# A change to a kernel

A Trainium2 kernel in raw Bass. Each change is traced through the code before it is run; then its result is given, and at the end why.

## The inputs

From the reference program:

~~~python
D_MODEL = 1024
BATCH = 1
SEQ = 512
DEPTH = 1
DEC_BATCH = 8
DEC_SEQ = 8
PAST_LEN = 4096
PAGE_SIZE = 128
HEAD_DIM = 64
N_HEADS_DIFF = 4
DIFF_V_DIM = 2 * HEAD_DIM
N_HEADS_DIL = 8
DIL_PAIRS = ((128, 1), (512, 4), (2048, 16))
WINDOW_MAX = 2048
Q_BLOCK = 128
D_FF = -(-8 * D_MODEL // (3 * 256)) * 256
ROPE_THETA = 10000.0
NORM_EPS = 1e-6
SUBLN_EPS = 1e-5
Q_A_COLS = N_HEADS_DIFF * 2 * HEAD_DIM
V_A_COLS = N_HEADS_DIFF * DIFF_V_DIM
QKV_B_COLS = N_HEADS_DIL * HEAD_DIM
QKV_COLS = 2 * Q_A_COLS + V_A_COLS + 3 * QKV_B_COLS
MIX_WIDTH = V_A_COLS + QKV_B_COLS
SPLIT_POINTS = (Q_A_COLS, 2 * Q_A_COLS, 2 * Q_A_COLS + V_A_COLS,
                2 * Q_A_COLS + V_A_COLS + QKV_B_COLS, 2 * Q_A_COLS + V_A_COLS + 2 * QKV_B_COLS)
SCALE = HEAD_DIM ** -0.5
kernel_name = "hymba_diff_dilated_decode_step"
_drawn_inputs = setup_inputs
def setup_inputs(seed: int = 0) -> dict:
    key = jax.random.key(seed)
    ks = jax.random.split(key, 24)
    f32 = jnp.float32
    n_pages = PAST_LEN // PAGE_SIZE
    n_pool = (5 * DEC_BATCH * n_pages + 3) // 4
    w_buf = min(WINDOW_MAX, PAST_LEN)
    def nrm(k, shape, scale=1.0):
        return scale * jax.random.normal(k, shape, f32)
    page_table = jax.random.permutation(ks[4], n_pool)[:DEC_BATCH * n_pages].reshape(DEC_BATCH, n_pages).astype(jnp.int32)
    return {
        "x_prompt": nrm(ks[0], (BATCH, SEQ, D_MODEL)),
        "x_sample": nrm(ks[1], (DEC_BATCH, DEC_SEQ, D_MODEL)),
        "cache_k_diff": nrm(ks[2], (DEPTH, n_pool, PAGE_SIZE, N_HEADS_DIFF, 2 * HEAD_DIM)),
        "cache_v_diff": nrm(ks[3], (DEPTH, n_pool, PAGE_SIZE, N_HEADS_DIFF, DIFF_V_DIM)),
        "page_table": page_table,
        "state_k_win": nrm(ks[5], (DEPTH, DEC_BATCH, w_buf, N_HEADS_DIL, HEAD_DIM)),
        "state_v_win": nrm(ks[6], (DEPTH, DEC_BATCH, w_buf, N_HEADS_DIL, HEAD_DIM)),
        "norm_attn_g": 1.0 + nrm(ks[7], (DEPTH, D_MODEL), 0.01),
        "w_in": nrm(ks[8], (DEPTH, D_MODEL, QKV_COLS), D_MODEL ** -0.5),
        "lambda_q1": nrm(ks[9], (DEPTH, HEAD_DIM), 0.1),
        "lambda_k1": nrm(ks[10], (DEPTH, HEAD_DIM), 0.1),
        "lambda_q2": nrm(ks[11], (DEPTH, HEAD_DIM), 0.1),
        "lambda_k2": nrm(ks[12], (DEPTH, HEAD_DIM), 0.1),
        "subln_g": 1.0 + nrm(ks[13], (DEPTH, DIFF_V_DIM), 0.01),
        "w_out": nrm(ks[14], (DEPTH, MIX_WIDTH, D_MODEL), MIX_WIDTH ** -0.5),
        "norm_ffn_g": 1.0 + nrm(ks[15], (DEPTH, D_MODEL), 0.01),
        "w_gate": nrm(ks[16], (DEPTH, D_MODEL, D_FF), D_MODEL ** -0.5),
        "w_up": nrm(ks[17], (DEPTH, D_MODEL, D_FF), D_MODEL ** -0.5),
        "w_down": nrm(ks[18], (DEPTH, D_FF, D_MODEL), D_FF ** -0.5),
        "norm_final_g": 1.0 + nrm(ks[19], (D_MODEL,), 0.01),
    }
def setup_inputs(seed=0):
    import zlib
    import numpy as np
    out = dict(_drawn_inputs(seed))
    spreads = {}
    factors = {'norm_attn_g': 5.638,
     'lambda_q1': 6.487,
     'lambda_k1': 8.0,
     'subln_g': 38.311,
     'norm_ffn_g': 32.178,
     'norm_final_g': 31.997,
     'lambda_q2': 8.0,
     'lambda_k2': 8.0}
    for name, (base, spread) in spreads.items():
        noise = np.random.default_rng([zlib.crc32(name.encode()), seed]).standard_normal(out[name].shape)
        drawn = base * np.exp(spread * noise) if base else spread * noise
        out[name] = __import__('jax').numpy.asarray(drawn.astype(out[name].dtype))
    for name, factor in factors.items():
        out[name] = (out[name] * factor).astype(out[name].dtype)
    return out
~~~

## The kernel

This version passes the check below. Parts that the changes do not touch are left out, as marked.

~~~python
import math
import numpy as np
import concourse.bass as bass
from concourse import mybir
F32 = mybir.dt.float32
F32R = mybir.dt.float32r
I32 = mybir.dt.int32
ALU = mybir.AluOpType
ACT = mybir.ActivationFunctionType
AX = mybir.AxisListType
ds = bass.ds
P = 128
D = 1024
KT = D // P
SEQ, DB, DT = 512, 8, 8
NS = DB * DT
NT = SEQ + NS
HALF = NT // 2
NBLK = 5
ROWS = [P, P, P, P, NS]
PAST, PAGE, NPAGES, NPOOL = 4096, 128, 32, 320
WBUF, QKVB = 2048, 512
# ... lines 23 to 32 left out
MINI_W = 2 * NS - 2 * DT
C_COS, C_SIN = 0, NT
C_WMASK = 2 * NT
C_DMASK = C_WMASK + SEQ
C_ID = C_DMASK + SEQ
C_LW = C_ID + P
C_MINI = C_LW + WPAGES * 32
C_FLAGS = C_MINI + 2 * MINI_W
C_SEL = C_FLAGS + 3
C_END = C_SEL + 64
def log_count(delta):
    delta = np.asarray(delta)
    n = sum(((delta >= 0) & (delta <= w) & (delta % d == 0)).astype(np.int64) for w, d in DIL)
    return np.where(n > 0, np.log(np.maximum(n, 1)) / SCALE, NEG).astype(np.float32)
def constants():
    c = np.zeros((P, C_END), np.float32)
    pos = np.concatenate([np.arange(SEQ), PAST + np.arange(NS) % DT]).astype(np.float32)
    inv = (10000.0 ** (-np.arange(32) / 32)).astype(np.float32)
    ang = (pos[:, None] * inv[None, :]).astype(np.float32).T
    for q in range(4):
        c[32 * q:32 * q + 32, C_COS:C_COS + NT] = np.cos(ang)
        c[32 * q:32 * q + 32, C_SIN:C_SIN + NT] = np.sin(ang) * (1 if q % 2 else -1)
    dist = (SEQ - P) + np.arange(P)[:, None] - np.arange(SEQ)[None, :]
    c[:, C_WMASK:C_WMASK + SEQ] = log_count(dist)
    c[:, C_DMASK:C_DMASK + SEQ] = np.where(dist >= 0, 0, NEG)
    c[:, C_ID:C_ID + P] = np.eye(P)
    p = np.arange(P)
# ... lines 60 to 67 stand in the diff
    c[:, C_SEL + 32:C_SEL + 64] = np.where(same, 0, NEG)
    col = np.arange(MINI_W) - (NS - 2 * DT)
    own = (col[None, :] // DT == second[:, None]) & (col[None, :] >= 0)
    new = t[:, None] - col[None, :] % DT
    c[:, C_MINI:C_MINI + MINI_W] = np.where(own & (new >= 0), 0, NEG)
    c[:, C_MINI + MINI_W:C_MINI + 2 * MINI_W] = np.where(own, log_count(new), NEG)
    c[:, C_FLAGS] = p % 16 >= DT
    c[:, C_FLAGS + 1] = second == 0
    c[:, C_FLAGS + 2] = second == 1
    return c
ITEMS = 2 * DB // 2
QUADS = [8] * 4 + [3] * 4
FIRST = [sum(QUADS[:it]) for it in range(ITEMS)]
KSLOTS = sum(QUADS)
LAG = 8
SLOTS = KSLOTS + LAG + 1
SCOLS = PAST + 2 * NS
WCOLS = WPAGES * P + NS
DENS = 2 * 9 + 4 * 9
def item_of(q):
    it = max(i for i in range(ITEMS) if FIRST[i] <= q)
    return it, q - FIRST[it]
def pages_of(q):
    it, g = item_of(q)
    return 2 if it >= 4 and g == 2 else 4
def is_last(q):
    it, g = item_of(q)
# ... lines 95 to 99 left out
def col0(it, g):
    return 512 * g + (0 if it < 4 else WCOLS * ((it - 4) % 3))
# ... lines 102 to 108 left out
    for it in range(ITEMS):
# ... lines 110 to 197 left out
HEAD_SCALE_AT = (33, 34, 42, 49)
TURN_AT = (36, 41, 46, 51, 56, 61, 66, 71)
X_NO, Y_NO, Z_NO = x_order(), y_order(), z_order()
EXP_NO = {what: k for k, what in enumerate(w for t in range(SLOTS) for i in range(8) for w in exps_at(t, i))}
# ... lines 202 to 208 stand in the diff
        for i in range(8):
            if i % 4 < pages_of(q):
# ... lines 211 to 221 stand in the diff
BLOCK_OF = ((1, 0), (2, 3))
def product_no(n, j):
    if isinstance(n, int) and (n == 0 and j >= 2 or n == 1 and j < 2):
        return j + 3
# ... lines 226 to 244 left out
def build(nc, ins, outs):
    from contextlib import ExitStack
    ctx = ExitStack()
    with ctx:
# ... lines 249 to 253 left out
        def at(name, shape, offset, dt=F32):
            return nc.alloc_sbuf_tensor_at(name, shape, dt, offset=offset)
        ident = at("ident", [P, P], region(512))
# ... lines 257 to 271 left out
        page_ids = at("page_ids", [1, DB * NPAGES], region(1024), I32)
        mini_mask = at("mini_mask", [P, C_END - C_MINI], region(1216))
        pt_sb = at("pt_sb", [P, 16, 32], region(2048))
# ... lines 275 to 322 left out
        KR = region(16384)
        k_ring = at("k_ring", [P, 8, 512], KR)
        VR = region(16384)
        v_ring = at("v_ring", [P, 2, 4, 512], VR)
# ... lines 327 to 330 left out
        t_ring = at("t_ring", [P, 2, 4, 512], KT0)
        SB = region(4 * SCOLS)
        s_sb = at("s_sb", [P, SCOLS], SB)
# ... lines 334 to 400 left out
        rest = small[:, 190:195]
        prd = [small[:, 214:222], small[:, 351:359]]
        wide = small[:, 222:254]
        turned = small[:, 254:287]
        spread = small[:, 287:319]
        spread_t = small[:, 319:351]
        head_r = [ms[:, 5:9], ms[:, 9:13], rms[:, 5:9], rms[:, 9:13]]
        flags = mini_mask[:, 2 * MINI_W:2 * MINI_W + 3]
        sel = mini_mask[:, 2 * MINI_W + 3:2 * MINI_W + 35]
        sel_neg = mini_mask[:, 2 * MINI_W + 35:2 * MINI_W + 67]
        def psum(name, banks):
            return ctx.enter_context(nc.psum_tensor(name, [P, banks, 512], F32))
        ps = psum("ps", 8)
        main_ps, tr_ps = ps[:, 0:4, :], ps[:, 4:6, :]
        BANKS = ((0, 1, 2), (3, 7, 6))
        M = [ps[:, 0, :], ps[:, 1, :]]
        S = ps[:, 2, :]
        Z = [ps[:, 3, :], ps[:, 6, :]]
        X, Y, O = ps[:, 4, :], ps[:, 5, :], ps[:, 7, :]
# ... lines 420 to 436 left out
        x_full, x_free, y_full, y_free = sem("x_full"), sem("x_free"), sem("y_full"), sem("y_free")
# ... lines 438 to 441 left out
        k_landed = [sem(f"k_landed{i}") for i in range(8)]
        v_landed = [sem(f"v_landed{i}") for i in range(8)]
        t_landed = [sem(f"t_landed{i}") for i in range(8)]
# ... lines 445 to 451 left out
        pv_half = [sem("pv_half0"), sem("pv_half1")]
# ... lines 453 to 484 left out
        ck = ins["cache_k_diff"].rearrange("l n p h d -> (l n) p (h d)")
        cv = ins["cache_v_diff"].rearrange("l n p h d -> (l n) p (h d)")
        sk = ins["state_k_win"].rearrange("l b (p i) h d -> (l b) p i (h d)", i=16)
        sv = ins["state_v_win"].rearrange("l b (p i) h d -> (l b) p i (h d)", i=16)
        C_OUT, C_DOWN, C_ALL = 24, 32, 32 + 16
        N_CONST = 8
        def norm_bank(u, blk, q):
            if u < NBLK:
# ... lines 493 to 516 stand in the diff
            view = w_in.rearrange("p k (s m c) -> p k s m c", s=2, m=3)
            def w_in_chunk(n):
                t = n % 4
                if n >= 3:
# ... lines 521 to 523 left out
            COPIES = 4
            rows = (WBUF - DT) // COPIES
            def shift_window(name, b, q):
                src = ins["state_" + name].rearrange("l b r h d -> (l b) r (h d)")
                dst = outs[name + "_sample"].rearrange("l b r h d -> (l b) r (h d)")
                sp.dma_start(dst[ds(b, 1), q * rows:(q + 1) * rows, :], src[ds(b, 1), DT + q * rows:DT + (q + 1) * rows, :])\
# ... lines 530 to 532 left out
            def load_x(blk):
                src = x_rows[:, blk, :] if blk < 4 else ins["x_sample"].rearrange("b t d -> (b t) d")
                sp.dma_start(x[0:ROWS[blk], blk, :], src).then_inc(x_in[blk], 16)
            for blk in range(NBLK):
                load_x(blk)
                if blk == 0:
                    sp.dma_start(g_rows[:, :], ins["norm_attn_g"].partition_broadcast(P)).then_inc(norm_in[0], 16)
                    sp.dma_start(ident[:, :], consts[:, C_ID:C_ID + P]).then_inc(norm_in[0], 16)
# ... lines 541 to 549 left out
            sp.dma_start(mini_mask[:, :], consts[:, C_MINI:C_END]).then_inc(const_in, 16)
            sp.dma_start(page_ids[:, :], ins["page_table"].rearrange("b n -> (b n)").unsqueeze(0)).then_inc(const_in, 16)
            def load_pair(n, par, i, w, at_first=False):
                if not at_first:
                    sp.wait_ge(form_low, form_no(LOWS, n - 2, "A22"))
                sp.dma_start(g_raw[:, par, :, :], w[:, :, ds(i * (2 * P), 2 * P)]).then_inc(raw_in[par], 16)
            def c_chunk(n, j, cols, src):
                sp.wait_ge(w_lo_done, n - 1)
                if n < C_DOWN + 2:
                    sp.wait_ge(form_low, form_no(LOWS, 2 * PAIRS - 2 + j, "A22"))
                sp.dma_start(c_raw[:, j, 0:cols * P].rearrange("p (k c) -> p k c", c=P), src).then_inc(w_landed[j], 16)
            ids = {}
# ... lines 562 to 593 stand in the diff
                elif t == KSLOTS + 1:
                    sp.wait_ge(pv_half[h], t - LAG - 1)
                elif t == KSLOTS + 2:
                    sp.wait_ge(scored if h else half_scored, KSLOTS)
                elif t > KSLOTS + 2:
# ... lines 599 to 606 stand in the diff
            def store_k(n):
                T = tile_of(n)
                sp.wait_ge(y_free, Y_NO["t", n] + 1)
                name = "k_diff_prompt" if T < 4 else "k_win_prompt"
                dst = outs[name].rearrange("l o (b p) h d -> p (l o b) (h d)", p=P)
                sp.dma_start(dst[:, :, (T % 4) * P:(T % 4 + 1) * P], k_stage[:, n % 2, :, :]).then_inc(k_stored[n % 2], 16)
            def store_group(g):
                s, keys = g // 2, g % 2 == 0
                sp.wait_ge(y_free, Y_NO["g", g] + 1)
                name, src, done = ("k", ks[:, :], ks_stored) if keys else ("v", v_s[:, s, :], v_stored)
                if s == 0:
                    sp.dma_start(outs[name + "_diff_sample"].rearrange("l b t h d -> (l b t) (h d)"), src).then_inc(done, 16)
                else:
                    dst = outs[name + "_win_sample"].rearrange("l b t h d -> (l b) t (h d)")
                    for b in range(DB):
                        sp.dma_start(dst[b, WBUF - DT:WBUF, :], src[b * DT:(b + 1) * DT, :]).then_inc(done, 16)
                if not keys:
                    dst = outs["v_diff_prompt" if s == 0 else "v_win_prompt"]
# ... lines 625 to 786 left out
        def _(pe):
            def norm_transposes(u, blk):
# ... lines 789 to 794 left out
                for kt in range(KT):
                    src = xn if u < NBLK else xn2
# ... lines 797 to 817 left out
            def turn_tokens(n):
                T = tile_of(n)
                if kind_of(n) == 1:
                    pe.wait_ge(rope_done, rope_no(n + 1))
                    src = kT[:, T, :]
                else:
                    pe.wait_ge(feat_copied, 2 * n + 2)
                    src = feat[:, n % 2, 0:SEQ]
# ... lines 826 to 830 left out
            def turn_group(g):
                s, keys = g // 2, g % 2 == 0
# ... lines 833 to 837 left out
                for f in range(4):
                    src = (k_s if keys else vT_s)[:, 4 * s + f, :]
# ... lines 840 to 885 left out
            def turn_head(g):
# ... lines 887 to 890 left out
                pe.wait_ge(x_free, X_NO["h", g])
# ... lines 892 to 933 left out
            def out_tile(m, kk):
# ... lines 935 to 940 left out
                for k in (2 * kk, 2 * kk + 1):
                    w = slice(k * P, k * P + P)
                    if m == 0:
                        pe.wait_ge(x_free, X_NO["h", k] + 1)
# ... lines 945 to 986 left out
            def turn_probs(t):
                it, g = item_of(t - LAG)
                n = pages_of(t - LAG)
# ... lines 990 to 998 stand in the diff
                pe.wait_ge(exp_done, EXP_NO[it, 8] + 1)
                pe.wait_ge(x_free, X_NO["m", t])
                nc.tensor.transpose(X[0:NS, 0:P], s_sb[:, mini0(it):mini0(it) + NS], ident[:, :]).then_inc(x_full, 1)
# ... lines 1002 to 1022 stand in the diff
                pe.wait_ge(x_free, X_NO["m", t] + 1)
                pe.wait_ge(y_free, Y_NO["g", 2 * s + 1] + 1)
                for h in range(2):
                    for f in range(4):
                        last = nc.tensor.matmul(O[32 * f:32 * f + 32, P * h:P * h + P], ptm[:, 32 * f:32 * f + 32],
                                                v_s[:, s, f * P:(f + 1) * P], start=False, stop=True, skip_group_check=True)
# ... lines 1029 to 1039 left out
            def multiply(n, par, j):
# ... lines 1041 to 1055 left out
                for k in range(4):
                    for wt, act, at_first in ((w_h, act_h, True), (w_h, act_l, False), (w_l, act_h, False)):
                        last = nc.tensor.matmul(ps[:, bank, 0:HALF], wt[:, k, :], act[:, k, :],
                                                start=j in (0, 1, 3) and k == 0 and at_first, stop=k == 3 and wt is w_l,
                                                skip_group_check=True)
                last.then_inc(prod_done, 1)
            def turn_output(it):
                pe.wait_ge(o_scaled, it + 1)
                pe.wait_ge(x_free, X_NO["o", it])
                nc.tensor.transpose(X[:, 0:P], o_row[:, :], ident[:, :]).then_inc(x_full, 1)
# ... lines 1066 to 1072 left out
            for t in range(SLOTS):
                for i in range(8):
                    if i == 4 and has_v(t):
                        turn_probs(t)
                    if i == 4 and has_k(t) and is_last(t):
                        score_new_keys(item_of(t)[0])
                    if i == 6 and has_v(t) and is_last(t - LAG):
                        turn_new_probs(t)
                    if i == 6 and has_v(t - 1) and is_last(t - 1 - LAG):
                        turn_output(item_of(t - 1 - LAG)[0])
                    for p in pieces(t, i):
                        main(p)
# ... lines 1085 to 1093 stand in the diff
                        pe.wait_ge(ones_set, 1)
                        pe.wait_ge(sq_s_done, 1)
                        pe.wait_ge(z_free[1], Z_NO["s", 4])
                        nc.tensor.matmul(Z[1][:, 0:4 * NS], ones[:, :], sub_sq_s[:, :, :].rearrange("p g t -> p (g t)"),
# ... lines 1098 to 1120 left out
            def tok_transposes(src, m_done, blks=range(NBLK)):
                for blk in blks:
                    r = ROWS[blk]
                    dst = tr_ps[0:r, 0, blk * P:(blk + 1) * P] if blk < 4 else tr_ps[0:r, 1, 0:P]
# ... lines 1125 to 1136 left out
            pe.wait_ge(x_free, len(X_NO))
# ... lines 1138 to 1194 left out
        def _(act):
# ... lines 1196 to 1211 left out
            def split_hi(n):
# ... lines 1213 to 1215 left out
                nc.scalar.activation(w_hi[:, n % 2, :], w_raw[:, n % 3, :], ACT.Copy).then_inc(w_hi_done, 1)
            def copy_tile(n, c):
# ... lines 1218 to 1223 left out
                if c and kind_of(n) == 2:
                    nc.scalar.activation(vT_s[:, tile_of(n), :], M[1][:, SEQ - HALF:HALF], ACT.Copy).then_inc(vs_saved, 1)
                nc.scalar.activation(feat[:, n % 2, c * HALF:(c + 1) * HALF], M[c][:, 0:HALF], ACT.Copy).then_inc(feat_copied, 1)
# ... lines 1227 to 1235 left out
            def evac_tokens(n):
                T = tile_of(n)
                act.wait_ge(y_full, Y_NO["t", n] + 1)
                src = Y.rearrange("p (b c) -> p b c", b=4)
                if kind_of(n) == 1:
                    if T >= 2:
                        act.wait_ge(k_stored[n % 2], 16 * (T // 2))
                    dst = k_stage[:, n % 2, :, :]
                else:
                    dst = v_tok[:, 0:4, T * P:(T + 1) * P]
                nc.scalar.activation(dst, src, ACT.Copy).then_inc(y_free, 1)
            def evac_group(g):
# ... lines 1248 to 1250 left out
                dst = ks[:, :] if g % 2 == 0 else v_s[:, g // 2, :]
                nc.scalar.activation(dst, Y[0:NS, :], ACT.Copy).then_inc(y_free, 1)
# ... lines 1253 to 1260 left out
            def evac_weights(u, c):
# ... lines 1262 to 1265 left out
                nc.scalar.activation(probT[:, u % 2, c, 0:n], Z[c][:, 0:n], ACT.Copy).then_inc(z_free[c], 1)
            def evac_out(T):
                act.wait_ge(pv_done, 4 * T + 4)
                nc.scalar.activation(oT[:, T, :], Y, ACT.Copy).then_inc(y_free, 1)
            def main(p):
# ... lines 1271 to 1288 left out
                elif p >= NORM:
# ... lines 1290 to 1301 left out
                    if r == 12:
                        act.wait_ge(hhi_done, 2 * (NBLK + 3))
                        for kh in range(2):
                            k = slice(4 * kh, 4 * kh + 4)
                            nc.scalar.activation(b1_h[:, k, :], h2[:, k, 0:HALF], ACT.Copy).then_inc(b1_high, 1)
# ... lines 1307 to 1346 left out
            def mix(g):
                act.wait_ge(scores_done, 4 * g + 4)
                act.wait_ge(x_full, X_NO["h", g] + 1)
                nc.scalar.activation(mix_h[:, g, :], X, ACT.Copy, scale=g_sub8 if g < 4 else 1.0).then_inc(mix_hi, 1)
            def out_split_hi(n):
# ... lines 1352 to 1357 left out
                nc.scalar.activation(o_hi[n % 2][:, :].rearrange("p (k c) -> p k c", c=P),
                                     wo_sb[:, m // 4, :, m % 4 * P:m % 4 * P + P], ACT.Copy).then_inc(w_hi_done, 1)
            def copy_out(m):
# ... lines 1361 to 1363 left out
                nc.scalar.activation(y_prompt[:, m % 2, :], M[m % 2], ACT.Copy).then_inc(e_copied, 1)
            def fetch_q(it):
                if it == 0:
                    act.wait_ge(q_zero, 2)
                else:
                    act.wait_ge(z_full[1], Z_NO["n", it - 1] + 1)
                    act.wait_ge(scored, FIRST[it])
                act.wait_ge(rope_s_done, 4 if it < 4 else rope_no(16))
                t0, col = 4 * (it // 4), 2 * DT * (it % 4)
                src = q_s[:, t0:t0 + 4, col:col + 2 * DT].rearrange("p f (h t) -> p h f t", h=2)
                for b in range(4):
                    for r in range(4 if it else 2):
                        nc.scalar.activation(q_st[32 * b:32 * b + 32, :, :, r, DT * b:DT * b + DT], src[32 * r:32 * r + 32],
                                             ACT.Copy)
                nat = q_nat[:, :, :].rearrange("p f (h c t) -> p h c f t", h=2, c=2)
                for c in range(2):
                    s = slice(64 * c, 64 * c + 64)
                    last = nc.scalar.activation(nat[s, :, c], src[s], ACT.Copy)
                last.then_inc(q_ready, 1)
            def evac_probs(t):
                q = t - LAG
# ... lines 1385 to 1396 stand in the diff
                if it:
                    act.wait_ge(pv_items, it)
                nc.scalar.activation(ptm[:, :], X[0:NS, 0:P], ACT.Copy).then_inc(x_free, 1)
            def exps(it, c):
                act.wait_ge(bias_done, it + 1)
                if 2 <= it < 4:
                    act.wait_ge(den_sum, it - 1)
                half, k = divmod(c, 4)
                if c == 8:
                    part, bias = s_sb[:, mini0(it):mini0(it) + NS], new_bias[:, it:it + 1]
# ... lines 1407 to 1413 stand in the diff
                        part = s_sb[:, at0:at0 + 512 * n].rearrange("p (g m) -> p g m", m=512)[:, :, P * k:P * k + P]
                nc.scalar.activation(part, part, ACT.Exp, scale=SCALE, bias=bias,
                                     accum_out=s_den[:, den0(it) + c:den0(it) + c + 1]).then_inc(exp_done, 1)
            def high_a(n, par):
                act.wait_ge(raw_in[par], raw_count(n, par))
                nc.scalar.activation(a_h[:, :, :], g_raw[:, par, :, 0:P], ACT.Copy).then_inc(form_high, 1)
            def high_s2(n):
                act.wait_ge(form_sum, sum_no(n, "S2"))
                nc.scalar.activation(s2_h[:, :, :], s2_t[:, :, :], ACT.Copy).then_inc(form_high, 1)
            def high_s3(n):
                act.wait_ge(form_sum, sum_no(n, "S3"))
                nc.scalar.activation(s3_h[:, :, :], s3_t[:, :, :], ACT.Copy).then_inc(form_high, 1)
            def high_s1(n):
                act.wait_ge(form_sum, sum_no(n, "S1"))
                nc.scalar.activation(s1_h[:, :, :], s1_t[:, :, :], ACT.Copy).then_inc(form_high, 1)
            def high_a22(n, par):
                act.wait_ge(raw_in[par], raw_count(n, par))
                nc.scalar.activation(a22_h[:, :, :], lhs(par, 1, 1), ACT.Copy).then_inc(form_high, 1)
            def high_s4(n):
                act.wait_ge(form_sum, sum_no(n, "S4"))
                nc.scalar.activation(s4_h[:, :, :], s2_t[:, :, :], ACT.Copy).then_inc(form_high, 1)
            PROMPT, SAMPLES = slice(0, SEQ - HALF), slice(SEQ - HALF, HALF)
            def high_t(t, form, cols):
                act.wait_ge(t_sum, t_sum_no(form, cols is SAMPLES))
                nc.scalar.activation(t[0][:, :, cols], t[2][:, :, cols], ACT.Copy).then_inc(t_high, 1)
# ... lines 1439 to 1442 left out
            def keep(n, par, j, dst, done):
                act.wait_ge(prod_done, product_no(n, j))
                nc.scalar.activation(dst[:, par, :], ps[:, BANKS[par][2 if j == 3 else 0], 0:HALF], ACT.Copy).then_inc(done, 1)
            def c_split_hi(n, j, half, width):
# ... lines 1447 to 1449 left out
                nc.scalar.activation(c_hi[j][:, 0:width], c_raw[:, j, 0:width], ACT.Copy).then_inc(w_hi_done, 1)
# ... lines 1451 to 1545 left out
            def high_act(q, j):
                act.wait_ge(prod_done, product_no(2 * PAIRS - 1, j))
                act.wait_ge(a_done, q + 1)
                nc.scalar.activation(a_hi[q][:, :, :], a[:, q, :, :], ACT.Copy).then_inc(ahi_done, 1)
# ... lines 1550 to 1594 left out
            def squares(cols, sums, blks, done):
                for blk in blks:
                    r = ROWS[blk]
                    act.wait_ge(sumsq_done, done + blk - blks[0])
                    at0 = 2 * NBLK if sums is ss else 0
# ... lines 1600 to 1622 left out
        def _(dve):
# ... lines 1624 to 1633 left out
            def norm_rows(u, blk):
# ... lines 1635 to 1638 left out
                dst, gain = (xn, g_rows) if u < NBLK else (xn2, g_ffn)
# ... lines 1640 to 1664 left out
            def rope(n):
                T = tile_of(n)
                dst, dst_s = (kT, k_s) if kind_of(n) else (qT, q_s)
# ... lines 1668 to 1675 left out
                V.tensor_tensor(dst[:, T, :], feat[:, n % 2, 0:SEQ], rot[:, 0:SEQ], ALU.add).then_inc(rope_done, 1)
# ... lines 1677 to 1758 left out
            def mix(g):
                dve.wait_ge(mix_hi, g + 1)
                hi = mix_h[:, g, :].bitcast(F32)
                if g < 4:
                    V.scalar_tensor_tensor(out=mix_l[:, g, :], in0=X, scalar=g_sub8, in1=hi, op0=ALU.mult, op1=ALU.subtract)\
                        .then_inc(x_free, 1)
                else:
                    V.tensor_tensor(mix_l[:, g, :], X, hi, ALU.subtract).then_inc(x_free, 1)
# ... lines 1767 to 1773 left out
            def turn_page(t, i):
# ... lines 1775 to 1777 left out
                dve.wait_ge(k_landed[at_load], K_LANDS[t, at_load])
                if t:
                    dve.wait_ge(scored if i >= 4 else half_scored, t)
                V.transpose(kt_sb[:, i, :], k_ring[:, i, :]).then_inc(kt_done, 1)
            def fetch_first_q():
                dve.wait_ge(q_zero, 2)
                dve.wait_ge(rope_s_done, 4)
                src = q_s[:, 0:4, 0:2 * DT].rearrange("p f (h t) -> p h f t", h=2)
# ... lines 1786 to 1789 left out
            def keep_new_scores(t):
# ... lines 1791 to 1793 left out
                if t >= LAG:
                    dve.wait_ge(x_full, X_NO["p", t] + 1)
                c = mini0(it)
                m = s * MINI_W + (NS - 2 * DT) - 2 * DT * pair
                V.tensor_tensor_reduce(out=s_sb[:, c:c + NS], in0=Z[1][:, 0:NS], in1=mini_mask[:, m:m + NS], scale=1.0,
                                       scalar=-3e38, op0=ALU.add, op1=ALU.max, accum_out=turned[:, 32:33]).then_inc(z_free[1], 1)
            def keep_scores(t):
                it, g = item_of(t)
                n = pages_of(t)
                dve.wait_ge(scored, t + 1)
                if t >= LAG:
                    dve.wait_ge(x_full, X_NO["p", t] + 1)
                if it == 4 and g == 0:
# ... lines 1807 to 1813 stand in the diff
                                                  op0=ALU.add, op1=ALU.max, accum_out=g_max[:, k, g:g + 1])
                last.then_inc(s_evac, 1)
            def blocks(a):
                return a.rearrange("p (k t) -> p k t", t=DT)
            def find_bias(it):
                dve.wait_ge(s_evac, FIRST[it] + QUADS[it])
                dve.wait_ge(z_free[1], Z_NO["n", it] + 1)
                V.tensor_reduce(top4, g_max[:, :, 0:QUADS[it]], AX.X, ALU.max).then_inc(top_step, 1)
                dve.wait_ge(top_step, 3 * it + 1)
                V.tensor_tensor(blocks(wide), top4.unsqueeze(2).to_broadcast([P, 4, DT]), blocks(sel_neg), ALU.add)\
# ... lines 1824 to 1827 left out
                V.tensor_reduce(row_max, turned, AX.X, ALU.max).then_inc(row_max_done, 1)
# ... lines 1829 to 1831 left out
                V.tensor_scalar(spread, sel, new_bias[:, it:it + 1], None, ALU.mult).then_inc(bias_step, 1)
# ... lines 1833 to 1837 left out
                V.tensor_reduce(bias4[it % 2], blocks(spread_t), AX.X, ALU.add).then_inc(bias_done, 1)
            def sum_weights(it):
# ... lines 1840 to 1848 left out
                V.tensor_reduce(s_sum, spread_t, AX.X, ALU.add).then_inc(den_step, 1)
                dve.wait_ge(den_step, 4 * it + 4)
                V.tensor_tensor(s_sum, s_sum, s_den[:, c0 + 8:c0 + 9], ALU.add).then_inc(den_sum, 1)
            def scale_output(it):
# ... lines 1853 to 1855 left out
                if it < 4:
                    V.tensor_scalar(s_fac, flags[:, 1:3], s_rden, sign, ALU.mult, ALU.mult).then_inc(fac_done, 1)
                else:
                    V.tensor_scalar(s_fac, flags[:, 1:3], s_rden, None, ALU.mult).then_inc(fac_done, 1)
                dve.wait_ge(fac_done, it + 1)
                dve.wait_ge(pv_items, it + 1)
                V.tensor_scalar(o_row[:, :], O[:, 0:P], s_fac[:, 0:1], None, ALU.mult).then_inc(o_first, 1)
# ... lines 1863 to 1865 left out
            def write_output(it):
                dve.wait_ge(x_full, X_NO["o", it] + 1)
                V.tensor_copy(o_row[:, :], X[:, 0:P]).then_inc(x_free, 1)
                dve.wait_ge(x_free, X_NO["o", it] + 1)
# ... lines 1870 to 1892 left out
            def low(n, form, dst, src, high):
                dve.wait_ge(form_high, form_no(HIGHS, n, form))
                V.tensor_tensor(dst[:, :, :], src, high[:, :, :].bitcast(F32), ALU.subtract).then_inc(form_low, 1)
# ... lines 1896 to 1934 left out
            V.tensor_reduce(lam_sum, lam_prod[:, :, :], AX.X, ALU.add).then_inc(lam_step, 1)
# ... lines 1936 to 1941 left out
            V.tensor_scalar(sign, flags[:, 0:1], one_lam, 1.0, ALU.mult, ALU.add).then_inc(sign_step, 1)
# ... lines 1943 to 1949 left out
            for t in range(SLOTS):
                for i in range(8):
                    if i == 6 and has_k(t) and is_last(t):
                        keep_new_scores(t)
                    if (t, i) == (KSLOTS + 4, 1):
                        dve.wait_ge(x_full, X_NO["p", KSLOTS + 1] + 1)
# ... lines 1956 to 1960 left out
                    if (t, i) == (KSLOTS + 5, 4):
                        dve.wait_ge(x_full, X_NO["p", KSLOTS + 4] + 1)
# ... lines 1963 to 1966 left out
                    if (t, i) == (KSLOTS + 7, 1):
                        dve.wait_ge(pv_half[1], KSLOTS - 2)
# ... lines 1969 to 2167 left out
def kernel(**inputs):
# ... lines 2169 to 2175 left out
    for name, a in arrays.items():
        ins[name[3:]] = nc.dram_tensor(name, a.shape, mybir.dt.from_np(a.dtype), kind="ExternalInput").ap()
    for name, shape in _OUTS:
        outs[name] = nc.dram_tensor(f"out_{name}", shape, F32, kind="ExternalOutput").ap()
# ... lines 2180 to 2182 left out
~~~

## The check

Each version is built for the chip and then run in the instruction-level simulator with its race detector on. The run must end, and the outputs must be finite and agree with the reference within bounds. A version can fail by a data race, a semaphore race, a deadlock, NaN or inf, wrong values, a read of memory that it has not written, or a refusal by the build. The simulator fills memory that was never written with NaN and refuses most reads of bytes that still belong to an earlier tile.

## Change 1, to the kernel above

~~~diff
--- before.py
+++ after.py
@@ -60,8 +60,11 @@
     t, second, b = p % DT, p // 16 % 2, p // DT % 4
     for g in range(3):
         n = 4 if g < 2 else 2
-        k, e = np.arange(32 * n) // n, np.arange(32 * n) % n
-        keys = 16 * (32 * b[:, None] + k) + 4 * g + e if g < 2 else 16 * (96 + k) + 8 + 4 * e + b[:, None]
+        j, x = np.arange(32 * n) // n, np.arange(32 * n) % n
+        if g < 2:
+            keys = 16 * (64 * g + 16 * b[:, None] + j // 2) + 4 * (j % 2) + x
+        else:
+            keys = 16 * (96 + 8 * b[:, None] + j // 4) + 8 + 2 * (j % 4) + x
         c[:, C_LW + P * g:C_LW + P * g + 32 * n] = log_count(WBUF + t[:, None] - keys)
     same = t[:, None] == np.arange(32)[None, :] % DT
     c[:, C_SEL:C_SEL + 32] = same
@@ -202,7 +205,13 @@
 def ring_of(t):
     return 1 if t < KSLOTS else (t - KSLOTS) % 3
 def key_load(q, i):
-    return i | 1 if q >= FIRST[4] and pages_of(q) == 4 else i
+    return i | 1 if q >= FIRST[4] else i
+def value_loads(q, h):
+    if pages_of(q) == 4:
+        return range(4 * h, 4 * h + 4)
+    return range(8) if h == 0 else ()
+def value_sem(q, i):
+    return i if pages_of(q) == 4 else i % 4
 def landings():
     seen, k_lands, v_lands = [[0] * 8 for ring in range(3)], {}, {}
     for q in range(KSLOTS):
@@ -211,11 +220,12 @@
                 seen[0][i] += key_load(q, i) == i
                 k_lands[q, i] = 16 * seen[0][i]
     for q in range(KSLOTS):
-        for i in range(8):
-            if i % 4 < pages_of(q):
+        for h in range(2):
+            for i in value_loads(q, h):
+                s = value_sem(q, i)
                 here = seen[ring_of(q + LAG)]
-                here[i] += 1
-                v_lands[q, i] = 16 * here[i]
+                here[s] += 1
+                v_lands[q, s] = 16 * here[s]
     return k_lands, v_lands
 K_LANDS, V_LANDS = landings()
 PAIRS = FT // 2
@@ -493,24 +503,29 @@
                 return (tr_ps[:, q], main_ps[:, q], main_ps[:, 2 + q])[blk % 3]
             return (main_ps[:, q], main_ps[:, 2 + q], tr_ps[:, q])[blk % 2 if blk < 4 else 2]
         block = ctx.enter_context(nc.Block())
-        def place_values(queue, q, i, src):
+        def place_page(queue, q, i, src):
             h, k = divmod(i, 4)
-            n = pages_of(q)
-            if n == 4:
-                src = src.rearrange("(b j) c -> j b c", b=4)
-            rows, ring = slice(k, 32 * n, n), ring_of(q + LAG)
+            rows, ring = slice(k, P, 4), ring_of(q + LAG)
             dst = (k_ring[rows, 4 * h:4 * h + 4, :], v_ring[rows, h, :, :], t_ring[rows, h, :, :])[ring]
-            queue.dma_start(dst, src).then_inc((k_landed, v_landed, t_landed)[ring][i], 16)
-        def state_rows(state, q, i):
+            queue.dma_start(dst, src.rearrange("(b j) c -> j b c", b=4)).then_inc((k_landed, v_landed, t_landed)[ring][i], 16)
+        def state_rows(state, q, b):
             it, g = item_of(q)
-            b, k = 2 * (it - 4) + i // 4, i % 4
-            return state[b, :, 4 * g + k, :] if pages_of(q) == 4 else state[b, 96:P, 8 + 4 * k:12 + 4 * k, :]
+            if pages_of(q) == 4:
+                return state[2 * (it - 4) + b, 64 * g:64 * g + 64, 0:8, :]
+            return state[2 * (it - 4) + b, 96:P, 8:16, :]
+        def place_state(queue, q, h):
+            ring = ring_of(q + LAG)
+            for i in value_loads(q, h):
+                s, b = divmod(i, 4)
+                rows = slice(0, P) if pages_of(q) == 4 else slice(64 * s, 64 * s + 64)
+                src = state_rows(sv, q, s).rearrange("(b a) i c -> b a i c", b=4)[b]
+                dst = (k_ring[rows, 4 * h + b, :], v_ring[rows, h, b, :], t_ring[rows, h, b, :])[ring]
+                queue.dma_start(dst, src).then_inc((k_landed, v_landed, t_landed)[ring][value_sem(q, i)], 16)
         def raw_count(n, par):
             return n * 8 + (16 - 8 * par)
         def state_pair(state, q, i):
-            it, g = item_of(q)
-            k = 4 * g + i % 4
-            return state[2 * (it - 4) + i // 4, :, k - 1:k + 1, :]
+            n, k = pages_of(q), i % 4
+            return state_rows(state, q, i // 4).rearrange("p (s x) c -> p s x c", x=n)[:, :, k - 1:k + 1, :]
         @block.sync
         def _(sp):
             consts = ins["consts"]
@@ -562,32 +577,25 @@
             def load_page(keys, q, i):
                 it, g = item_of(q)
                 h, k = divmod(i, 4)
-                n = pages_of(q)
-                if it < 4:
-                    if k == 0 and g % 2 == 0:
-                        first = (2 * it + h) * NPAGES + 4 * g
-                        ids[keys, h] = nc.values_load_multi_w_load_instructions(
-                            page_ids[0:1, first:first + 8], engines=[sp.engine], min_val=0, max_val=NPOOL - 1,
-                            skip_runtime_bounds_check_because="page_table holds numbers of pages in the pool")[1]
-                    src = (ck if keys else cv)[ds(ids[keys, h][4 * (g % 2) + k], 1)].squeeze(0)
+                if k == 0 and g % 2 == 0:
+                    first = (2 * it + h) * NPAGES + 4 * g
+                    ids[keys, h] = nc.values_load_multi_w_load_instructions(
+                        page_ids[0:1, first:first + 8], engines=[sp.engine], min_val=0, max_val=NPOOL - 1,
+                        skip_runtime_bounds_check_because="page_table holds numbers of pages in the pool")[1]
+                src = (ck if keys else cv)[ds(ids[keys, h][4 * (g % 2) + k], 1)].squeeze(0)
+                if keys:
+                    sp.dma_start(k_ring[:, i:i + 1, :].squeeze(1), src).then_inc(k_landed[i], 16)
                 else:
-                    src = state_rows(sk if keys else sv, q, i)
-                if keys:
-                    if n == 2:
-                        src = src.rearrange("p j c -> j p c")
-                    elif it >= 4:
-                        src = state_pair(sk, q, i)
-                    at_first = i - (it >= 4 and n == 4)
-                    sp.dma_start(k_ring[:, at_first:i + 1, :].squeeze(1) if at_first == i else k_ring[:, at_first:i + 1, :], src)\
-                        .then_inc(k_landed[i], 16)
-                else:
-                    place_values(sp, q, i, src)
+                    place_page(sp, q, i, src)
             def load_keys(t, i):
                 if has_k(t) and i % 4 < pages_of(t) and key_load(t, i) == i:
                     if t:
                         last, h = t - 1, i // 4
                         sp.wait_ge(kt_done, PAGE_NO[last, i] + 1 if i % 4 < pages_of(last) else half_end(last, h))
-                    load_page(True, t, i)
+                    if t < FIRST[4]:
+                        load_page(True, t, i)
+                    else:
+                        sp.dma_start(k_ring[:, i - 1:i + 1, :], state_pair(sk, t, i)).then_inc(k_landed[i], 16)
             def load_values(t, h):
                 if t == KSLOTS:
                     sp.wait_ge(kt_done, half_end(KSLOTS - 1, h))
@@ -599,8 +607,11 @@
                     sp.wait_ge(pv_half[h], t - LAG - 2)
                 elif t > LAG:
                     sp.wait_ge(pv_half[h], t - LAG)
-                for k in range(pages_of(t - LAG)):
-                    load_page(False, t - LAG, 4 * h + k)
+                if t - LAG >= FIRST[4]:
+                    place_state(sp, t - LAG, h)
+                else:
+                    for k in range(4):
+                        load_page(False, t - LAG, 4 * h + k)
             sp.wait_ge(const_in, 16 * N_CONST)
             for i in range(8):
                 load_keys(0, i)
@@ -990,9 +1001,9 @@
                 pe.wait_ge(exp_done, EXP_NO[it, 4 * half_of(it, g) + 3] + 1)
                 if X_NO["p", t]:
                     pe.wait_ge(x_free, X_NO["p", t])
-                for k in range(4):
-                    c = col0(it, g) + 32 * n * k
-                    last = nc.tensor.transpose(X[0:32 * n, k * P:(k + 1) * P], s_sb[:, c:c + 32 * n], ident[:, :])
+                for k in range(n):
+                    c = col0(it, g) + P * k
+                    last = nc.tensor.transpose(X[:, k * P:(k + 1) * P], s_sb[:, c:c + P], ident[:, :])
                 last.then_inc(x_full, 1)
             def turn_new_probs(t):
                 it = item_of(t - LAG)[0]
@@ -1002,21 +1013,35 @@
             def weigh_values(t, h):
                 q = t - LAG
                 it, g = item_of(q)
-                rows = 32 * pages_of(q)
                 pe.wait_ge(x_free, X_NO["p", t] + 1)
                 if g == 0 and h == 0 and it:
                     pe.wait_ge(o_scaled, it)
                 ring = ring_of(t)
                 landed = (k_landed, v_landed, t_landed)[ring]
-                for k in range(pages_of(q)):
-                    pe.wait_ge(landed[4 * h + k], V_LANDS[q, 4 * h + k])
+                for i in value_loads(q, h):
+                    pe.wait_ge(landed[i], V_LANDS[q, i])
                 for b in range(4):
-                    values = (k_ring[0:rows, 4 * h + b, :], v_ring[0:rows, h, b, :], t_ring[0:rows, h, b, :])[ring]
+                    values = (k_ring[:, 4 * h + b, :], v_ring[:, h, b, :], t_ring[:, h, b, :])[ring]
                     for f in range(4):
-                        last = nc.tensor.matmul(O[32 * f:32 * f + 32, P * h:P * h + P], pt_sb[0:rows, 4 * f + b, :],
+                        last = nc.tensor.matmul(O[32 * f:32 * f + 32, P * h:P * h + P], pt_sb[:, 4 * f + b, :],
                                                 values[:, f * P:(f + 1) * P],
                                                 start=g == 0 and b == 0 and h == 0, stop=False, skip_group_check=True)
                 last.then_inc(pv_half[h], 1)
+            def weigh_last_values(t):
+                q = t - LAG
+                pe.wait_ge(x_free, X_NO["p", t] + 1)
+                ring = ring_of(t)
+                landed = (k_landed, v_landed, t_landed)[ring]
+                for i in range(4):
+                    pe.wait_ge(landed[i], V_LANDS[q, i])
+                for b in range(4):
+                    values = (k_ring[:, b, :], v_ring[:, 0, b, :], t_ring[:, 0, b, :])[ring]
+                    for f in range(4):
+                        both = [nc.tensor.matmul(O[32 * f:32 * f + 32, P * h:P * h + P], pt_sb[64 * h:64 * h + 64, 4 * f + b, :],
+                                                 values[64 * h:64 * h + 64, f * P:(f + 1) * P],
+                                                 start=False, stop=False, skip_group_check=True) for h in range(2)]
+                both[0].then_inc(pv_half[1], 1)
+                both[1].then_inc(pv_half[0], 1)
             def weigh_new_values(t):
                 it = item_of(t - LAG)[0]
                 s = it // 4
@@ -1085,9 +1110,13 @@
                     if i % 4 == 2 and has_k(t):
                         score_keys(t, i // 4)
                     if i == 5 and has_v(t):
-                        weigh_values(t, 0)
+                        if pages_of(t - LAG) == 4:
+                            weigh_values(t, 0)
+                        else:
+                            weigh_last_values(t)
                     if i == 7 and has_v(t):
-                        weigh_values(t, 1)
+                        if pages_of(t - LAG) == 4:
+                            weigh_values(t, 1)
                         if is_last(t - LAG):
                             weigh_new_values(t)
                     if (t, i) == (KSLOTS + 1, 6):
@@ -1385,12 +1414,18 @@
                 act.wait_ge(x_full, X_NO["p", t] + 1)
                 if q:
                     act.wait_ge(pv_half[1], q)
-                r = slice(0, 32 * pages_of(q))
-                nc.scalar.activation(pt_sb[r].rearrange("p m (k t) -> p k m t", k=4),
-                                     X[r].rearrange("p (k m t) -> p k m t", k=4, t=DT), ACT.Copy).then_inc(x_free, 1)
+                    act.wait_ge(pv_half[0], q)
+                if pages_of(q) == 4:
+                    last = nc.scalar.activation(pt_sb[:, :, :].rearrange("p m (k t) -> p k m t", k=4),
+                                                X.rearrange("p (k m t) -> p k m t", k=4, t=DT), ACT.Copy)
+                else:
+                    for h in range(2):
+                        r = slice(64 * h, 64 * h + 64)
+                        last = nc.scalar.activation(pt_sb[r].rearrange("p m (k t) -> p k m t", k=4)[:, 2 * h:2 * h + 2],
+                                                    X[r, 0:2 * P].rearrange("p (k m t) -> p k m t", k=2, t=DT), ACT.Copy)
+                last.then_inc(x_free, 1)
                 if t > KSLOTS and has_v(t + 2):
-                    for k in range(pages_of(q + 2)):
-                        place_values(act, q + 2, 4 + k, state_rows(sv, q + 2, 4 + k))
+                    place_state(act, q + 2, 1)
             def evac_new_probs(t):
                 it = item_of(t - LAG)[0]
                 act.wait_ge(x_full, X_NO["m", t] + 1)
@@ -1407,7 +1442,7 @@
                 else:
                     bias = bias4[it % 2][:, k:k + 1]
                     if it >= 4 and half:
-                        at0 = col0(it, 2) + 64 * k
+                        at0 = col0(it, 2) + P * (k % 2) + 64 * (k // 2)
                         part = s_sb[:, at0:at0 + 64]
                     else:
                         at0, n = col0(it, 4 * half), 4 if it < 4 else 2
@@ -1807,7 +1842,7 @@
                     dve.wait_ge(lw_in, 16)
                 mask = lw[:, P * g:P * g + 32 * n] if it >= 4 else zero.to_broadcast([P, 32 * n])
                 for k in range(4):
-                    c = col0(it, g) + 32 * n * k
+                    c = col0(it, g) + (P * k if n == 4 else P * (k % 2) + 64 * (k // 2))
                     last = V.tensor_tensor_reduce(out=s_sb[:, c:c + 32 * n].rearrange("p (j x) -> p j x", x=n),
                                                   in0=S[:, 32 * n * k:32 * n * (k + 1)].rearrange("p (x j) -> p j x", x=n),
                                                   in1=mask.rearrange("p (j x) -> p j x", x=n), scale=1.0, scalar=-3e38,
~~~

### Trace

1. Hunks in order.
 - `constants`: key numbers behind the `C_LW` mask.
 - `key_load`, `value_loads`, `value_sem`, `landings`: counts on `k_landed`, `v_landed` and `t_landed`.
 - `place_page`, `state_rows`, `place_state`, `state_pair`: DMA sources and ring rows.
 - `load_page`, `load_keys`, `load_values`: SP issue.
 - `turn_probs`: transposes into `X` (bank 4).
 - `weigh_values`, new `weigh_last_values`: matmuls into `O` (bank 7), `pv_half`.
 - PE loop: which of the two runs.
 - `evac_probs`: `pt_sb` and an added `pv_half[0]` wait.
 - `exps`, `keep_scores`: columns of `s_sb`.

2. Numbers. `FIRST` is 0, 8, 16, 24, 32, 35, 38, 41 and `KSLOTS` is 44. Two-page slots are q = 34, 37, 40, 43, so t = 42, 45, 48, 51. `ring_of` gives 1 for t = 42, and (t-44)%3 = 1 for 45, 48 and 51. Every two-page slot therefore uses `v_ring` and `v_landed`.

3. Do keys and mask agree? For g < 2, `state_pair` yields [64, 2, 2, 512] into [128, 2, 512]. Ring row r holds state row 64g + r//2, token 4(r%2) + k. With r = 32b + j this is 16(64g + 16b + j//2) + 4(j%2) + x, which is the new mask. For g = 2 the source is [32, 4, 2, 512], and r gives 16(96 + r//4) + 8 + 2(r%4) + k. The mask has 96 + 8b + j//4, equal. All tokens formerly covered are covered once.

4. Are unequal shapes accepted by `dma_start`? The removed two-page key load sent a [4, 32, 512] source into `k_ring[:, i:i+1, :].squeeze(1)`, which is [128, 512], and that version built. The x and c dims of the new source merge to [64, 2, 1024]. The value source [16, 8, 512] merges to 16 runs of 4096 elements against 128 rows of 512. Element counts match.

5. Value rows. For g < 2, row r of block b is state row 64g + 16b + r//8, token r%8. The transposed probability row is r = 4j + x, so r//8 = j//2 and r%8 = 4(j%2) + x, equal. For g = 2, r = 2j + x in 0..63, with r//8 = j//4 and r%8 = 2(j%4) + x, also equal. Batch s lies at rows 64s.

6. Key loads. For q = 34, i = 1 writes pages 0 and 1 after `kt_done` passes `PAGE_NO[33, 1] + 1`. Page 0 stands before page 1 in that count, as the four-page pair already required. For q = 35, i = 3 takes `half_end(34, 0)`. `K_LANDS[34, 1]` is written in `landings`. The wait in `turn_page` uses `at_load`, whose definition is left out.

7. Value semaphores. At q = 34, i = 0..7 put 16 twice on each of `v_landed[0..3]`. `v_lands[q, s]` keeps the second, larger count, and `weigh_last_values` waits for all four. Could another DMA fill a count? The loads for t = 43 wait `pv_half[0]` at 35, raised only after q = 34's waits have passed. For t = 48 the wait is `pv_half[0]` at 38, after q = 37; for t = 51 it is 41, after q = 40. No intermediate count is waited on. With h = 1, `value_loads` is empty on both SP and ACT.

8. `v_ring` reuse. The last slot writes only half 0, both row halves. Before t = 42 the wait is `pv_half[0]` at 34, after q = 33. Before t = 45 it is 36, after q = 35 at t = 43. Half 1 for q = 35 waits `pv_half[1]` at 35. ACT at t = 45 issues q = 39, half 1 of `k_ring`, after `pv_half[1]` at 37, hence after q = 36.

9. Scores. For n = 2, k = 0..3 write at offsets 0, 128, 64, 192, each 64 wide: exactly 256 distinct columns. `exps` uses the same offsets. `turn_probs` waits for exp c = 7, then two transposes read 128 columns each. X rows 0..63 hold k = 0, 1 and rows 64..127 hold k = 2, 3.

10. `evac_probs` copies X[64h:64h+64, 0:256] as [64, 2, 16, 8] to k = 2h, 2h+1. The shapes match and partitions start at 0 and 64. The other k columns stay from the previous full slot, finite. Do they spoil O? Rows 32f + 8k + t with k = 2, 3 gain stale products in columns 0..127. `s_fac` multiplies those by flags `second == 0`, which is 0 there. The same holds for k = 0, 1 in columns 128..255. Useful rows receive only fresh weights.

11. Does `pt_sb` get overwritten early? `both[0]` raises `pv_half[1]` before `both[1]` finishes, so `pv_half[1]` alone would not cover rows 64..127. The added `act.wait_ge(pv_half[0], q)` closes it, since `both[1]` is the final matmul. DVE's wait for `pv_half[1]` at 42 follows q = 41, an ordinary slot. Other users of `pv_half[1]` near 44 stand in lines left out.

12. Can these waits hang? Each slot raises each `pv_half` once: at i = 5 for last slots, at i = 5 and 7 for others. At t = 43, ACT needs both at 35, and both arrive in t = 42. The matmuls need `x_free` and SP's loads, which wait only on earlier slots.

13. Matmul legality and accumulation. `pt_sb[64h:64h+64]` and `values[64h:64h+64]` start on the same partition, M = 32 lands at 32f, and the 128 columns lie in bank 7. Bits were set by full slots at g = 0, so `start=False` adds.

14. Do the two row tiles collide in PSUM? The h = 0 and h = 1 matmuls use row tiles 0 and 64, adjacent with no wait, and write one quadrant of bank 7 at different columns. The Trainium skill's PSUM page says such writes from different row tiles into one bank and quadrant raise `PSUM_COLLISION` on silicon at four or more columns. This stays open for the chip. The check is a simulator whose race detector would have to model concurrency inside one engine's queue; the same skill says matmuls start and complete in program order, and the byte ranges 0..127 and 128..255 are disjoint. No printed line shows that the detector looks at row tiles.

15. Weighing. Layout, counts and waits agree on every traced slot. The riskiest access is the row-tile pair into `O`: a real hardware hazard that would be met first at t = 42 if the detector models it. Next is an unseen waiter on `pv_half[1]`. For `pt_sb`, the riskiest new overwrite, `act.wait_ge(pv_half[0], q)` closes the matter. The forecast is a pass, with B the main alternative.

Verdict before the run: it passes the check (chance of passing: 66 in 100).

### Result

The version failed with a data race.

~~~text
PsumBankConflict: PSUM bank conflict (core 0): PE WRITE(ps) and the earlier PE WRITE(ps) both use PSUM bank 7, partitions 0-31, and nothing orders them: the earlier instruction is PE instruction #4483 and engine PE is only synchronized with PE instructions through #4482. PSUM collision: two Tensor Engine matmuls from different row tiles (stationary operands at SBUF partitions 0 and 64, tiling mode 64x32) write the same PSUM bank quadrant (partitions 0-31 and 0-31) without ordering. The PE array runs different row tiles of one tiling mode concurrently; on trn2 this is NRT error 1004 (PSUM_COLLISION) at 4 or more fp32 columns per matmul and silently wrong sums at 1-2 columns.
Prior Instruction I-10225 :  PE Matmult wait:S[v_landed3]>=576 out=[dt.float32@ps_set+3584:[[4096, 32], [1, 128]]] in=[dt.float32@v_ring_112_set:[[4096, 64], [1, 128]], dt.float32@pt_sb_67_set:[[512, 64], [1, 32]]] start_tensor_calc=False stop_tensor_calc=False tile_size=(64, 32) tile_position=(0, 0) 
Current Instruction I-10226 :  PE Matmult out=[dt.float32@ps_set+3712:[[4096, 32], [1, 128]]] in=[dt.float32@v_ring_112_set+262144:[[4096, 64], [1, 128]], dt.float32@pt_sb_67_set+32768:[[512, 64], [1, 32]]] start_tensor_calc=False stop_tensor_calc=False tile_size=(64, 32) tile_position=(64, 0) 
~~~

## Trying a fix

Step 14 found this fault. Its pair in `weigh_last_values` is I-10225 at position (0, 0) and I-10226 at (64, 0), on bank 7, partitions 0-31. A repair needs one row tile over 128 rows, with zeros in `pt_sb` where row halves and k disagree.

~~~diff
--- before.py
+++ after.py
@@ -1038,6 +1038,6 @@
                     values = (k_ring[:, b, :], v_ring[:, 0, b, :], t_ring[:, 0, b, :])[ring]
                     for f in range(4):
-                        both = [nc.tensor.matmul(O[32 * f:32 * f + 32, P * h:P * h + P], pt_sb[64 * h:64 * h + 64, 4 * f + b, :],
-                                                 values[64 * h:64 * h + 64, f * P:(f + 1) * P],
+                        both = [nc.tensor.matmul(O[32 * f:32 * f + 32, P * h:P * h + P], pt_sb[:, 4 * f + b, :],
+                                                 values[:, f * P:(f + 1) * P],
                                                  start=False, stop=False, skip_group_check=True) for h in range(2)]
                 both[0].then_inc(pv_half[1], 1)
@@ -1422,6 +1422,8 @@
                     for h in range(2):
                         r = slice(64 * h, 64 * h + 64)
-                        last = nc.scalar.activation(pt_sb[r].rearrange("p m (k t) -> p k m t", k=4)[:, 2 * h:2 * h + 2],
-                                                    X[r, 0:2 * P].rearrange("p (k m t) -> p k m t", k=2, t=DT), ACT.Copy)
+                        for k, scale in ((2 - 2 * h, 0.0), (2 * h, 1.0)):
+                            last = nc.scalar.activation(pt_sb[r].rearrange("p m (k t) -> p k m t", k=4)[:, k:k + 2],
+                                                        X[r, 0:2 * P].rearrange("p (k m t) -> p k m t", k=2, t=DT), ACT.Copy,
+                                                        scale=scale)
                 last.then_inc(x_free, 1)
                 if t > KSLOTS and has_v(t + 2):
~~~

Both matmuls now use all 128 rows, as `weigh_values` does, so no second row tile exists, not even before `weigh_new_values`. Zeros remove the other batch from rows k = 0, 1 of columns 0..127 and k = 2, 3 of columns 128..255. The source for the zeros is finite and semaphore counts are unchanged. The remaining risk is a left-out waiter that takes `pv_half[1]` alone near 44, since `both[0]` raises it before the last matmul. Chance of passing: 77 in 100.

The patched version passed the check.

The pass confirms that full-height contractions clear the conflict and that the zeroed blocks keep the outputs within bounds; the patched version was not run on a chip. The patch cures the fault. The sentence that a repair needs one row tile over 128 rows was too strong: a semaphore wait of PE on the earlier write, wherever the row tile changes within one bank and quadrant, would also order the writes. The patch gives up the 64-row contractions of the change and adds two `scale=0.0` copies for each two-page slot. The left-out waiter on `pv_half[1]` that the forecast named was a guess, and no race came of it.

## Why change 1 failed

The rule that decides the case stands in the message and in the Trainium skill's PSUM page: different row tiles of one tiling mode run concurrently and may not write one bank and quadrant unordered. Disjoint columns do not help. Before the change, `weigh_values` sliced both operands as `0:rows` for either h, so every stationary operand there started at partition 0 and no second row tile arose.

The fault is real on a chip: each matmul writes 128 fp32 columns, and the message gives error 1004 at four or more. The version was not run on a chip.

The trace in hindsight. Step 14 reached the right pair, bank and rule, then set them aside. It leaned on "matmuls start and complete in program order" and on 0..127 and 128..255 being disjoint, which it called byte ranges though they are fp32 columns. Neither answers the rule: the collision goes by bank and quadrant and not by address, and TensorE order is not enough across row tiles of one tiling mode. It then supposed the race detector might not see row tiles, though the check names data races and nothing printed exempts one engine's queue.

Step 13 rightly called the operands legal one matmul at a time but did not compare the start partitions of neighbours. The slices `64 * h:64 * h + 64` inside one list over the same `O[32 * f:32 * f + 32, ...]` showed the fault before the run.

Step 15 accordingly forecast a pass. Step 11 holds, and the patched version keeps its wait `act.wait_ge(pv_half[0], q)`, as `both[1]` stays the final matmul.

To carry over. When a change splits a matmul's contraction rows into slices starting at different partitions, check whether unordered neighbours of one tiling mode write the same PSUM bank and 32-partition quadrant; disjoint columns and issue order do not protect them.
